# A change to a kernel

A Trainium2 kernel in raw Bass. Each change is traced through the code before it is run; then its result is given, and at the end why.

## The inputs

From the reference program:

~~~python
D_MODEL = 1024
BATCH = 1
SEQ = 256
DEPTH = 2
N_MIXERS = 2
N_ATTN_LAYERS = (DEPTH + 1) // 2
N_GDN_LAYERS = DEPTH // 2
D_FF = 2816
NORM_EPS = 1e-6
ATTN_Q_HEADS = 16
ATTN_KV_HEADS = 4
ATTN_HEAD_DIM = 64
ATTN_GROUP = ATTN_Q_HEADS // ATTN_KV_HEADS
WINDOW = 128
ATTN_BLOCK = 128
ROPE_DIM = ATTN_HEAD_DIM // 4
ROPE_THETA = 500000.0
ATTN_Q_W = ATTN_Q_HEADS * ATTN_HEAD_DIM
ATTN_KV_W = ATTN_KV_HEADS * ATTN_HEAD_DIM
ATTN_IN = ATTN_Q_W + 2 * ATTN_KV_W
GDN_HEADS = 8
GDN_DK = 128
GDN_DV = 128
GDN_CONV = 4
GDN_CHUNK = 64
GDN_QK_W = GDN_HEADS * GDN_DK
GDN_V_W = GDN_HEADS * GDN_DV
GDN_CONV_W = 2 * GDN_QK_W + GDN_V_W
GDN_IN = GDN_CONV_W + GDN_V_W + 2 * GDN_HEADS
kernel_name = "hybrid_swa_sink_gdn_macaron"
_drawn_inputs = setup_inputs
def setup_inputs(seed: int = 0) -> dict:
    key = jax.random.key(seed)
    ks = jax.random.split(key, 24)
    f32 = jnp.float32
    def nrm(k, shape, fan_in):
        return jax.random.normal(k, shape, f32) * (fan_in ** -0.5)
    def gain(k, shape):
        return 1.0 + 0.05 * jax.random.normal(k, shape, f32)
    x = jax.random.normal(ks[0], (BATCH, SEQ, D_MODEL), f32)
    positions = (jnp.arange(SEQ, dtype=jnp.int32)[None, :]
                 + jax.random.randint(ks[1], (BATCH, 1), 0, 4096, dtype=jnp.int32))
    dt = jnp.exp(jax.random.uniform(ks[17], (N_GDN_LAYERS, GDN_HEADS), f32, np.log(1e-3), np.log(1e-1)))
    return {
        "x": x,
        "positions": positions,
        "ffn1_norm": gain(ks[2], (DEPTH, D_MODEL)),
        "ffn1_w_gate_up": nrm(ks[3], (DEPTH, D_MODEL, 2 * D_FF), D_MODEL),
        "ffn1_w_down": nrm(ks[4], (DEPTH, D_FF, D_MODEL), D_FF),
        "mix_norm": gain(ks[5], (DEPTH, D_MODEL)),
        "ffn2_norm": gain(ks[6], (DEPTH, D_MODEL)),
        "ffn2_w_gate_up": nrm(ks[7], (DEPTH, D_MODEL, 2 * D_FF), D_MODEL),
        "ffn2_w_down": nrm(ks[8], (DEPTH, D_FF, D_MODEL), D_FF),
        "attn_w_in": nrm(ks[9], (N_ATTN_LAYERS, D_MODEL, ATTN_IN), D_MODEL),
        "attn_b_in": 0.02 * jax.random.normal(ks[10], (N_ATTN_LAYERS, ATTN_IN), f32),
        "attn_sinks": jax.random.normal(ks[11], (N_ATTN_LAYERS, ATTN_Q_HEADS), f32),
        "attn_w_out": nrm(ks[12], (N_ATTN_LAYERS, ATTN_Q_W, D_MODEL), ATTN_Q_W),
        "attn_b_out": 0.02 * jax.random.normal(ks[13], (N_ATTN_LAYERS, D_MODEL), f32),
        "gdn_w_in": nrm(ks[14], (N_GDN_LAYERS, D_MODEL, GDN_IN), D_MODEL),
        "gdn_conv_w": nrm(ks[15], (N_GDN_LAYERS, GDN_CONV, GDN_CONV_W), GDN_CONV),
        "gdn_A_log": jnp.log(jax.random.uniform(ks[16], (N_GDN_LAYERS, GDN_HEADS), f32, 1.0, 16.0)),
        "gdn_dt_bias": dt + jnp.log(-jnp.expm1(-dt)),
        "gdn_norm_w": gain(ks[18], (N_GDN_LAYERS, GDN_DV)),
        "gdn_w_out": nrm(ks[19], (N_GDN_LAYERS, GDN_V_W, D_MODEL), GDN_V_W),
        "final_norm": gain(ks[20], (D_MODEL,)),
    }
def setup_inputs(seed=0):
    import zlib
    import numpy as np
    out = dict(_drawn_inputs(seed))
    spreads = {}
    factors = {'gdn_norm_w': 2.681}
    for name, (base, spread) in spreads.items():
        noise = np.random.default_rng([zlib.crc32(name.encode()), seed]).standard_normal(out[name].shape)
        drawn = base * np.exp(spread * noise) if base else spread * noise
        out[name] = __import__('jax').numpy.asarray(drawn.astype(out[name].dtype))
    for name, factor in factors.items():
        out[name] = (out[name] * factor).astype(out[name].dtype)
    return out
~~~

## The kernel

This version passes the check below. Parts that the changes do not touch are left out, as marked.

~~~python
from contextlib import ExitStack
import numpy as np
import concourse.bass as bass
from concourse import mybir
ALU = mybir.AluOpType
ACT = mybir.ActivationFunctionType
F32 = mybir.dt.float32
F32R = mybir.dt.float32r
BF16 = mybir.dt.bfloat16
I32 = mybir.dt.int32
AX = mybir.AxisListType.X
P = 128
D = 1024
SEQ = 256
TT = SEQ // P
KT = D // P
DFF = 2816
FC = 256
NCH = DFF // FC
# ... lines 20 to 24 left out
HQ, HKV, DH = 16, 4, 64
# ... lines 26 to 29 left out
GH, DK = 8, 128
HG = 4
NG = GH // HG
CONV = 4
LEVELS = [2, 4, 8, 16, 32, 64]
GU_UNITS = 2 * NCH
DOWN_UNITS = DFF // (2 * P)
FFN_UNITS = GU_UNITS + DOWN_UNITS
ATT_IN_UNITS, OUT_UNITS = 6, D // (2 * P)
GDN_IN_UNITS = 4 * NG * 2
U_FFN = [0] * 4
# ... lines 41 to 45 left out
U_GDN = U_FFN[2] + FFN_UNITS
# ... lines 47 to 77 left out
FILL_NO = [FIRST_FILLS + n + (2 if items[-1] + 2 > Q_STEP else 0) for n, items in enumerate(FILLS)]
OUTS = [(c, t) for c in range(2) for t in range(TT)]
OUT_LAST = [max(i for i, (t1, p) in enumerate(ITEMS) if t1 == t and p // HALF_PAIRS == c) for c, t in OUTS]
OUT_PV = [ITEM_FILL[i] + 1 for i in OUT_LAST]
# ... lines 82 to 92 stand in the diff
PI_BELOW = 3.1415925
INV_FREQ = THETA ** (-np.arange(0, 2 * ROT, 2, dtype=np.float32) / (2 * ROT))
def build(nc, x, positions, ffn1_norm, ffn1_w_gate_up, ffn1_w_down, mix_norm, ffn2_norm,
# ... lines 96 to 98 left out
    with ctx:
        def sb(name, shape, dt=F32, where=ctx):
            return where.enter_context(nc.sbuf_tensor(name, shape, dt))
        def sem(name):
            return ctx.enter_context(nc.semaphore(name))
# ... lines 104 to 110 left out
        y_sb = sb("y_sb", [P, TT, D])
        ident = sb("ident", [P, P])
# ... lines 113 to 159 left out
        with ExitStack() as gdn_mem:
            g_oT_hi = sb("g_oT_hi", [P, KT, SEQ], F32R, gdn_mem)
            g_oT_lo = sb("g_oT_lo", [P, KT, SEQ], F32R, gdn_mem)
            cT = [sb(f"{n}_T", [P, HG, SEQ], F32, gdn_mem) for n in "qkv"]
            v_beta = sb("v_beta", [P, TT, HG, DK], F32, gdn_mem)
            k_dec = sb("k_dec", [P, HG, DK], F32, gdn_mem)
            k_w = sb("k_w", [P, HG, DK], F32, gdn_mem)
            ident_g = sb("ident_g", [P, P], BF16, gdn_mem)
            future = sb("future", [P, P], BF16, gdn_mem)
# ... lines 169 to 175 stand in the diff
            sc = sb("sc", [P, 14, TT, HG], F32, gdn_mem)
            head_vec = sb("head_vec", [P, 3, GH], F32, gdn_mem)
            sb("to_grid_2", [P, 88], F32, gdn_mem)
            with ExitStack() as early:
                wba_hi = sb("wba_hi", [P, KT, P], F32R, early)
                wba_lo = sb("wba_lo", [P, KT, P], F32R, early)
                ba_T = sb("ba_T", [P, SEQ], F32, early)
# ... lines 183 to 192 stand in the diff
        ACC = [(6, 7), (0, 1)]
        GATE_UP = [(6, 7), (0, 1), (2, 3)]
# ... lines 195 to 197 left out
        part_loaded = [[sem(f"part_loaded{u}_{j}") for j in range(4)] for u in range(FIRST)]
# ... lines 199 to 205 left out
        x_loaded = [[sem(f"x_loaded{t}_{half}") for half in range(2)] for t in range(TT)]
# ... lines 207 to 227 left out
        hT_lo_ready = sem("hT_lo_ready")
# ... lines 229 to 254 left out
        ba_psum = sem("ba_psum")
        ba_ready = sem("ba_ready")
# ... lines 257 to 262 left out
        z_silu = sem("z_silu")
        z_ready = sem("z_ready")
        g_fill = sem("g_fill")
        g_evac_act = sem("g_evac_act")
# ... lines 267 to 273 left out
        X_odd = sem("X_odd")
# ... lines 275 to 279 left out
        A_ready = sem("A_ready")
        Aqk_ready = sem("Aqk_ready")
# ... lines 282 to 292 stand in the diff
        W_ready = sem("W_ready")
        S_psum = sem("S_psum")
# ... lines 295 to 303 left out
        y_ready = [[sem(f"y_ready{t}_{half}") for half in range(2)] for t in range(TT)]
        out_stored = sem("out_stored")
        def rounds(eng, f, body):
            if f == 0:
                body(0)
            with eng.Fori(1 if f == 0 else 0, (NCH - 1) // 2) as i:
                body(i)
        def wait_split(eng, u0, i=0):
            eng.wait_ge(split_ready, u0 + 1 + 4 * i)
# ... lines 313 to 319 stand in the diff
        def raw_wait(u0, i):
            return 32 * (u0 // RING + (0 if u0 % RING < FIRST else 1)) + 32 * i
        @block.sync
        def _(sp):
# ... lines 324 to 389 left out
            for t in range(TT):
                for half in range(2):
                    at = slice(half * BANK, (half + 1) * BANK)
                    if (t, half) != (1, 0):
                        sp.wait_ge(y_ready[t][half], 1)
                        sp.dma_start(out[0, t * P:(t + 1) * P, at], y_sb[:, t, at]).then_inc(out_stored, 16)
            sp.wait_ge(out_stored, 16 * 2 * TT)
        @block.gpsimd
        def _(pool):
            steps = [0]
            def after(ins):
                steps[0] += 1
                ins.then_inc(pool_step, 1)
                pool.wait_ge(pool_step, steps[0])
            after(pool.memset(ident[:], 0.0))
            pool.affine_select(ident[:], ident[:], pattern=[[-1, P]], compare_op=ALU.not_equal, fill=1.0,
                               base=0, channel_multiplier=1).then_inc(ident_ready, 1)
# ... lines 407 to 415 left out
            pool.affine_select(score_mask[:, 1, :], score_mask[:, 1, :], pattern=[[-1, P]],
                               compare_op=ALU.is_ge, fill=MASKED, base=0,
                               channel_multiplier=1).then_inc(a_mask, 1)
# ... lines 419 to 446 left out
            pool.wait_ge(unit_done, U_GDN)
# ... lines 448 to 452 left out
            after(pool.memset(upper[:], 1.0))
            pool.affine_select(future[:], future[:], pattern=[[-1, P]], compare_op=ALU.is_ge, fill=-MASKED,
                               base=0, channel_multiplier=1)
            pool.affine_select(upper[:], upper[:], pattern=[[1, P]], compare_op=ALU.is_ge, fill=0.0,
                               base=0, channel_multiplier=-1)
            after(pool.memset(level1[:], 0.0))
            for b in LEVELS:
                pool.memset(level[b][:], 1.0)
# ... lines 461 to 485 stand in the diff
                                       norm_w[:].unsqueeze(1).broadcast_to([P, HG, DK]),
                                       ALU.mult).then_inc(z_ready, 1)
            pool.wait_ge(rstd_ready, RSTD_FINAL + 1)
            pool.wait_ge(xw_ready, 2)
            pool.tensor_scalar(y_sb[:, 0, BANK:D], y_sb[:, 0, BANK:D], rstd[:, 0:1], None,
                               ALU.mult).then_inc(y_ready[0][1], 1)
        @block.scalar
        def _(act):
            def split_hi(u0, i=0):
                act.wait_ge(raw_loaded[u0 % RING], raw_wait(u0, i))
                if u0 >= RING:
                    act.wait_ge(unit_done, u0 - RING + 1 + 4 * i)
                act.activation(w_hi[u0 % RING][:], w_raw[u0 % RING][:], ACT.Copy).then_inc(hi_ready, 1)
            def parts_hi(u0):
                for j in range(4):
                    act.wait_ge(part_loaded[u0][j], 16)
                    at = slice(j * BANK, (j + 1) * BANK)
                    act.activation(w_hi[u0][:, at], w_raw[u0][:, at], ACT.Copy).then_inc(
# ... lines 504 to 509 left out
            def enter_hi(e, ns=range(4)):
                for n in ns:
                    t, half = quarters(e)[n]
                    act.wait_ge(xT_psum, 4 * e + n + 1)
                    for j in range(4):
                        kt = 4 * half + j
                        z = act.activation(xT_hi[:, kt, t * P:(t + 1) * P],
                                           bank[ENTER_BANKS[t] + half][:, j * P:(j + 1) * P], ACT.Copy,
                                           scale=norm_cols[:, norm_col(e, kt):norm_col(e, kt) + 1])
                    z.then_inc(xT_hi_ready, 1)
            def hT_hi_part(f, j, i):
                act.wait_ge(hT_psum, NCH * f + j + 1 + 2 * i)
                act.activation(hT_hi[:, bass.ds((j + 2 * i) * BANK, BANK)], bank[4 + j % 2][:],
                               ACT.Copy).then_inc(hT_hi_ready, 1)
            def gate_chunk(f, j, i, before):
                u, c = U_FFN[f] + 2 * j, NCH * f + j
                act.wait_ge(unit_done, u + 2 + 4 * i)
                for t in range(TT):
                    if c >= 2 or looped(i):
                        act.wait_ge(h_ready, 2 * (c - 2) + t + 1 + 4 * i)
                    act.activation(silu_g[j % 2][:, t, :], bank[gu_banks(j)[t]][:, 0:FC], ACT.Silu,
# ... lines 531 to 537 stand in the diff
                if f == 0:
                    enter_hi(e, range(1, 3))
                    parts_hi(1)
# ... lines 541 to 547 left out
                if f == 3:
                    act.wait_ge(unit_done, U_FFN[3])
                    act.dma_start(final_w[:], final_norm.rearrange("(o n) -> o n", o=1).broadcast_to([P, D])
                                  ).then_inc(final_loaded, 16)
                root(RSTD_FFN[f])
                act.wait_ge(rstd_ready, RSTD_FFN[f])
                gate_chunk(f, 0, 0, False)
                if f == 0:
# ... lines 556 to 562 stand in the diff
                    if u + GU_UNITS + d + RING < U_END:
                        split_hi(u + GU_UNITS + d + RING)
                    if d == 0:
                        hT_hi_part(f, NCH - 1, 0)
            for n, w in enumerate([ffn1_norm, mix_norm, ffn2_norm]):
# ... lines 568 to 572 left out
            act.activation(norm_cols[:], bank[7][:, 0:NORM_ROWS], ACT.Copy).then_inc(cols_ready, 1)
            act.wait_ge(cols_ready, 1)
            act.wait_ge(xT_psum, 1)
            for j in range(4):
                act.activation(xT_hi[:, j, 0:P], bank[FIRST_BANKS[j]][:, 0:P], ACT.Copy,
                               scale=norm_cols[:, norm_col(0, j):norm_col(0, j) + 1]).then_inc(
# ... lines 579 to 581 left out
                act.activation(w_hi[0][:, at], w_raw[0][:, at], ACT.Copy).then_inc(first_hi if j < 3 else hi_ready, 1)
# ... lines 583 to 585 left out
            act.dma_start(b_in[:], attn_b_in[0:1, :].broadcast_to([P, 3 * BANK])).then_inc(a_loaded, 16)
            act.dma_start(b_out[:], attn_b_out[0:1, :].broadcast_to([P, D])).then_inc(a_loaded, 16)
            act.dma_start(sink[:], attn_sinks[0:1, :].broadcast_to([P, HQ])).then_inc(a_loaded, 16)
# ... lines 589 to 597 left out
            def att_evac(f, dst, src):
                act.wait_ge(a_fill, f + 1)
                act.activation(dst, src, ACT.Copy).then_inc(a_evac, 1)
# ... lines 601 to 612 left out
            for s in range(STEPS + 1):
                if s < len(ITEMS):
# ... lines 615 to 620 left out
                    for h in range(2):
                        act.activation(pr[:, h, 0:keys], bank[6 + s % 2][:, h * keys:(h + 1) * keys], ACT.Exp,
                                       scale=DH ** -0.5, bias=sm_nmax[:, s, h:h + 1], accum_out=sm_sum[:, s, h:h + 1])
# ... lines 624 to 633 left out
                for n, (c, t) in enumerate(OUTS):
                    if s == OUT_STEP[n]:
                        act.wait_ge(pv_done, OUT_PV[n])
                        act.activation(a_oT_hi[:, 4 * c:4 * c + 4, t * P:(t + 1) * P],
                                       bank[2 * c + t][:].rearrange("p (k n) -> p k n", k=4),
                                       ACT.Copy).then_inc(o_hi_ready, 1)
# ... lines 640 to 651 left out
            act.wait_ge(unit_done, U_GDN)
            act.dma_start(wba[:], gdn_w_in[0].rearrange("(t p) n -> p t n", p=P)[:, :, 4 * D:4 * D + 2 * GH]
                          ).then_inc(g_loaded, 16)
            act.dma_start(head_vec[:, 0, :], gdn_A_log[0:1, :].broadcast_to([P, GH])).then_inc(g_loaded, 16)
            act.dma_start(head_vec[:, 1, :], gdn_dt_bias[0:1, :].broadcast_to([P, GH])).then_inc(g_loaded, 16)
            act.dma_start(norm_w[:], gdn_norm_w[0:1, :].broadcast_to([P, DK])).then_inc(g_loaded, 16)
# ... lines 658 to 660 left out
            act.activation(wba_hi[:, :, 0:2 * GH], wba[:], ACT.Copy).then_inc(wba_hi_ready, 1)
            def conv(g, part, meanwhile=None):
                n = 4 * g + part
                act.wait_ge(unit_done, U_GDN + 2 * n + 2)
# ... lines 665 to 679 left out
            def squares(g, f, row, signal):
                t = f % 2
                act.wait_ge(g_fill, FILLS_G * g + f + 1)
# ... lines 683 to 686 left out
            def g_copy(g, f, dst):
                act.wait_ge(g_fill, FILLS_G * g + f + 1)
                act.activation(dst, bank[4 + f % 2][:].rearrange("p (h n) -> p h n", h=HG),
                               ACT.Copy).then_inc(g_evac_act, 1)
            def copy(ready, value, dst, b, signal):
                act.wait_ge(ready, value)
                act.activation(dst, bank[b][:].rearrange("p (h n) -> p h n", h=HG), ACT.Copy).then_inc(signal, 1)
            for g in range(NG):
                def b_and_a():
                    act.wait_ge(ba_psum, 1)
                    act.activation(ba_T[:], bank[6][:, 0:SEQ], ACT.Copy).then_inc(ba_ready, 1)
                def k_scaled():
                    act.wait_ge(k_scales, g + 1)
                    for h in range(HG):
                        z = act.activation(k_dec[:, h, :], bank[4][:, h * DK:(h + 1) * DK], ACT.Copy,
                                           scale=gates[:, 4, 0, HG * g + h:HG * g + h + 1])
                    z.then_inc(g_evac_k, 1)
                    for h in range(HG):
                        z = act.activation(k_w[:, h, :], bank[5][:, h * DK:(h + 1) * DK], ACT.Copy,
# ... lines 706 to 712 stand in the diff
                    act.activation(gates[:, 7], gates[:, 0], ACT.Exp, scale=-1.0).then_inc(gate_act, 1)
                    act.activation(gates[:, 8], gates[:, 6], ACT.Exp).then_inc(gate_act, 1)
# ... lines 715 to 721 left out
                for t in range(TT):
                    squares(g, t, 0, g_evac_act)
                for t in range(TT):
                    act.wait_ge(decay_diff, TT * g + t + 1)
                    act.activation(Lm[t][:], Lm[t][:], ACT.Exp, scale=-1.0).then_inc(decay_exp, 1)
                act.activation(spare[:], norm_cols[:, 0:1], ACT.Sqrt)
                for t in range(TT):
                    squares(g, FILL_K + t, 1, kq_ssq)
# ... lines 730 to 737 stand in the diff
                        act.wait_ge(O_final, TT * g)
                    act.activation(y_sb[:, t, 0:HG * DK].rearrange("p (h n) -> p h n", h=HG), bank[t][:].rearrange("p (h n) -> p h n", h=HG),
# ... lines 740 to 755 stand in the diff
                act.activation(spare[:], norm_cols[:, 0:1], ACT.Sqrt)
                copy(U_psum, TT * g + 2, Y[1][:], U_BANK[1], U_ready)
                for t in range(TT):
                    act.wait_ge(O_ready, TT * g + t + 1)
                    for h in range(HG):
                        z = act.activation(AT[t][:, h, :], Lm[t][:, h, :], ACT.Square, accum_out=sc[:, 8, t, h:h + 1])
                    z.then_inc(O_ssq, 1)
                act.wait_ge(o_inv, g + 1)
                act.activation(sc[:, 7], sc[:, 11], ACT.Sqrt).then_inc(o_root, 1)
                split_hi(U_GDN + 8 * g + 10)
                for t in range(TT):
                    act.wait_ge(g_fill, FILLS_G * g + FILL_O + t + 1)
                    act.activation(g_oT_hi[:, HG * g:HG * (g + 1), t * P:(t + 1) * P],
                                   bank[4 + t][:].rearrange("p (h n) -> p h n", h=HG),
                                   ACT.Copy).then_inc(o_hi_ready, 1)
# ... lines 771 to 779 left out
            def final_scale(t, half):
# ... lines 781 to 783 left out
                act.activation(y_sb[:, t, at], y_sb[:, t, at], ACT.Copy,
                               scale=rstd[:, t:t + 1]).then_inc(y_ready[t][half], 1)
# ... lines 786 to 794 left out
            act.dma_start(out[0, P:2 * P, 0:BANK], y_sb[:, 1, 0:BANK]).then_inc(out_stored, 16)
        @block.vector
        def _(dve):
            steps = [0]
            def after(ins):
                steps[0] += 1
                ins.then_inc(vec_step, 1)
                dve.wait_ge(vec_step, steps[0])
            def split_lo(u0, i=0):
                dve.wait_ge(hi_ready, u0 + 1 + 4 * i)
                dve.tensor_tensor(w_lo[u0 % RING][:], w_raw[u0 % RING][:], w_hi[u0 % RING][:].bitcast(F32),
                                  ALU.subtract).then_inc(split_ready, 1)
            def parts_lo(u0):
                for j in range(4):
# ... lines 809 to 813 left out
                    dve.tensor_tensor(w_lo[u0][:, at], w_raw[u0][:, at], w_hi[u0][:, at].bitcast(F32),
                                      ALU.subtract).then_inc(part_split if j < 3 else split_ready, 1)
# ... lines 816 to 838 left out
            def hT_lo_part(f, j, i):
                dve.wait_ge(hT_hi_ready, NCH * f + j + 1 + 2 * i)
                at = bass.ds((j + 2 * i) * BANK, BANK)
                dve.tensor_tensor(hT_lo[:, at], bank[4 + j % 2][:], hT_hi[:, at].bitcast(F32),
                                  ALU.subtract).then_inc(hT_lo_ready, 1)
            def gate_chunk(f, j, i, before):
                u, c = U_FFN[f] + 2 * j, NCH * f + j
                for t in range(TT):
                    dve.wait_ge(silu_ready, 2 * c + t + 1 + 4 * i)
                    if t == 0 and (c >= 2 or looped(i)):
                        dve.wait_ge(hT_psum, c - 1 + 2 * i)
                    dve.scalar_tensor_tensor(h_row[j % 2][:, t, :], bank[gu_banks(j)[t]][:, FC:2 * FC],
                                             rstd[:, t:t + 1], silu_g[j % 2][:, t, :],
# ... lines 852 to 858 stand in the diff
                    for t in range(TT):
                        for half in range(2):
# ... lines 861 to 863 left out
                        dve.tensor_scalar(diag_rstd[:, t, :], ident[:], rstd[:, t:t + 1], None,
# ... lines 865 to 885 left out
            def ffn(f, factor):
                u = U_FFN[f]
                enter(E_FFN[f], factor)
                split_lo(u + RING - 1)
# ... lines 890 to 896 stand in the diff
                    if u + GU_UNITS + d + RING < U_END:
                        split_lo(u + GU_UNITS + d + RING)
                    if d == 0:
                        hT_lo_part(f, NCH - 1, 0)
            dve.wait_ge(cols_ready, 1)
            for j in range(4):
# ... lines 903 to 915 left out
                dve.tensor_tensor(w_lo[0][:, at], w_raw[0][:, at], w_hi[0][:, at].bitcast(F32),
                                  ALU.subtract).then_inc(first_split if j < 3 else split_ready, 1)
# ... lines 918 to 958 left out
            for s in range(STEPS + 1):
# ... lines 960 to 984 left out
                for n, (c, t) in enumerate(OUTS):
                    if s == OUT_STEP[n]:
                        dve.wait_ge(o_hi_ready, n + 1)
                        dst = slice(t * P, (t + 1) * P)
                        dve.tensor_tensor(a_oT_lo[:, 4 * c:4 * c + 4, dst],
                                          bank[2 * c + t][:].rearrange("p (k n) -> p k n", k=4),
                                          a_oT_hi[:, 4 * c:4 * c + 4, dst].bitcast(F32),
                                          ALU.subtract).then_inc(o_lo_ready, 1)
# ... lines 993 to 1003 left out
            dve.tensor_tensor(wba_lo[:, :, 0:2 * GH], wba[:], wba_hi[:, :, 0:2 * GH].bitcast(F32),
                              ALU.subtract).then_inc(wba_ready, 1)
            def conv(g, part, split=True):
                n = 4 * g + part
                for shift in range(1, CONV):
                    for h in range(HG):
# ... lines 1010 to 1018 left out
                        elif h == HG - 1:
                            after(z)
                if part < 2 and split:
                    split_lo(U_GDN + 2 * n + 4)
                    if n:
                        split_lo(U_GDN + 2 * n + 5)
            def gate(ins):
# ... lines 1026 to 1035 stand in the diff
                conv(g, 0)
                if g == 0:
                    dve.wait_ge(dec_psum, 1)
                    dve.wait_ge(g_loaded, 16 * G_LOADS)
                    ba = bank[7][:, 0:TT * P].rearrange("p (t c) -> p t c", t=TT)
                    gate(dve.tensor_tensor(gates[:, 5], ba[:, :, GH:2 * GH],
                                           head_vec[:, 1, :].unsqueeze(1).broadcast_to([P, TT, GH]), ALU.add))
# ... lines 1043 to 1068 left out
                dve.wait_ge(g_evac_act, EVACS_G * g + 2)
# ... lines 1070 to 1072 left out
                dve.reciprocal(sc[:, 2:4], sc[:, 2:4]).then_inc(kq_inv, 1)
# ... lines 1074 to 1078 left out
                for t in range(TT):
                    dve.wait_ge(decay_exp, TT * g + t + 1)
                    dve.wait_ge(KK_psum, TT * g + t + 1)
                    for h in range(HG):
                        z = dve.scalar_tensor_tensor(Y[t][:, h, :], bank[KK_BANK[t]][:, h * P:(h + 1) * P],
                                                     sc[:, 5, t, h:h + 1], Lm[t][:, h, :], ALU.mult, ALU.mult)
                    z.then_inc(A_ready, 1)
# ... lines 1086 to 1094 stand in the diff
                split_lo(U_GDN + 8 * g + 8)
                for t in range(TT):
                    dve.wait_ge(QK_psum, TT * g + t + 1)
                    dve.tensor_tensor(Lm[t][:].rearrange("p h n -> p (h n)"), bank[QK_BANK[t]][:],
                                      Lm[t][:].rearrange("p h n -> p (h n)"), ALU.mult).then_inc(Aqk_ready, 1)
                nl = len(LEVELS)
# ... lines 1101 to 1119 stand in the diff
                dve.wait_ge(QS_psum, g + 1)
                for h in range(HG):
                    z = dve.tensor_scalar(Lm[1][:, h, :], bank[QS_BANK][:, h * P:(h + 1) * P],
# ... lines 1123 to 1126 left out
                dve.tensor_tensor(Lm[1][:].rearrange("p h n -> p (h n)"),
# ... lines 1128 to 1133 left out
                dve.reciprocal(sc[:, 11], sc[:, 10]).then_inc(o_inv, 1)
# ... lines 1135 to 1144 left out
                for t in range(TT):
                    dve.wait_ge(o_hi_ready, 4 + TT * g + t + 1)
                    dst = slice(t * P, (t + 1) * P)
                    dve.tensor_tensor(g_oT_lo[:, HG * g:HG * (g + 1), dst],
                                      bank[4 + t][:].rearrange("p (h n) -> p h n", h=HG),
                                      g_oT_hi[:, HG * g:HG * (g + 1), dst].bitcast(F32),
                                      ALU.subtract).then_inc(o_lo_ready, 1)
# ... lines 1152 to 1157 left out
            def final_weight(t, half):
                at = slice(half * BANK, (half + 1) * BANK)
                dve.tensor_tensor(y_sb[:, t, at], x_sb[:, t, at], final_w[:, at], ALU.mult).then_inc(xw_ready, 1)
# ... lines 1161 to 1185 left out
        def _(pe):
# ... lines 1187 to 1238 left out
            def gate_chunk(f, j, i):
                u, c = U_FFN[f] + 2 * j, NCH * f + j
                if j and (c >= 2 or looped(i)):
                    pe.wait_ge(h_ready, 2 * (c - 1) + 4 * i)
                for kh in range(2):
                    in_unit(u + kh, i, kh, gu_banks(j), E_FFN[f] if j == 0 else None)
# ... lines 1245 to 1277 left out
            def ffn(f, e_next):
                gate_chunk(f, 0, 0)
                if f == 0:
                    pe.wait_ge(conv_loaded, 16)
                    pe.transpose(bank[5][:, 0:CONV_ROWS], conv_rows,
# ... lines 1283 to 1296 stand in the diff
                    pe.transpose(bank[5][:, 0:P], ident[:], ident[:])
            pe.wait_ge(ident_ready, 1)
            warm(14)
            pe.wait_ge(rows_loaded, 16 * 3)
            pe.transpose(bank[7][:, 0:NORM_ROWS], norm_rows, ident[0:NORM_ROWS, 0:NORM_ROWS]).then_inc(cols_psum, 1)
# ... lines 1302 to 1405 left out
            def g_transposes(g, f, source):
                t = f % 2
                if f < 2:
                    if g:
# ... lines 1410 to 1420 stand in the diff
                wait_split(pe, u0)
                if e is not None:
# ... lines 1423 to 1431 left out
                z.then_inc(unit_done, 1)
            def heads(b, a, m, ready=None):
# ... lines 1434 to 1444 stand in the diff
                    g_transposes(g, FILL_O + t, lambda t, h: Lm[t][:, h, :])
            q_T, k_T, v_T = cT
            nl = len(LEVELS)
            for g in range(NG):
                u = U_GDN + 8 * g
# ... lines 1450 to 1492 left out
                for t in range(TT):
                    g_transposes(g, FILL_K + t, lambda t, h: k_T[:, h, tile[t]])
                for t in range(TT):
                    heads(KK_BANK[t], lambda h: k_T[:, h, tile[t]],
# ... lines 1497 to 1499 left out
                for t in range(TT):
                    pe.wait_ge(A_ready, TT * g + t + 1)
# ... lines 1502 to 1543 stand in the diff
                heads(O_BANK[0], lambda h: AqkT[0][:, h, :], lambda h: Y[0][:, h, :]).then_inc(O_psum, 1)
                pe.wait_ge(W_ready, g + 1)
                pe.wait_ge(S_ready, g + 1)
                for h in range(HG):
                    o = bank[U_BANK[1]][:, h * P:(h + 1) * P]
                    pe.matmul(o, XT[1][:, h, :], v_beta[:, 1, h, :], start=True, stop=False)
                    z = pe.matmul(o, X[1][:, h, :], X[0][:, h, :], start=False, stop=True)
                z.then_inc(U_psum, 1)
                heads(QS_BANK, lambda h: q_T[:, h, tile[1]], lambda h: X[0][:, h, :]).then_inc(QS_psum, 1)
                pe.wait_ge(U_ready, TT * g + 2)
                heads(O_BANK[1], lambda h: AqkT[1][:, h, :], lambda h: Y[1][:, h, :]).then_inc(O_psum, 1)
# ... lines 1555 to 1568 left out
_OUT = (1, SEQ, D)
def kernel(**inputs):
# ... lines 1571 to 1574 left out
    for name in _INS:
        a = np.ascontiguousarray(inputs[name])
        arrays[f"in_{name}"] = a
        args.append(nc.dram_tensor(f"in_{name}", a.shape, mybir.dt.from_np(a.dtype), kind="ExternalInput").ap())
    args.append(nc.dram_tensor("out_0", _OUT, F32, kind="ExternalOutput").ap())
# ... lines 1580 to 1582 left out
~~~

## The check

Each version is built for the chip and then run in the instruction-level simulator with its race detector on. The run must end, and the outputs must be finite and agree with the reference within bounds. A version can fail by a data race, a semaphore race, a deadlock, NaN or inf, wrong values, a read of memory that it has not written, or a refusal by the build. The simulator fills memory that was never written with NaN and refuses most reads of bytes that still belong to an earlier tile.

## Change 1, to the kernel above

~~~diff
--- before.py
+++ after.py
@@ -82,11 +82,11 @@
 OUT_STEP = [i + 4 for i in OUT_LAST]
 CONV_BANKS = [(0, 1), (2, 3), (6, 7)]
 R_BANK, KK_BANK, QK_BANK = [0, 1], [2, 3], [6, 7]
-Y_BANK, Z_BANK, ZT_BANK = [2, 3], [6, 0], [7, 1]
+Y_BANK, Z_BANK, XT_BANK = [2, 3], [6, 0], [7, 1]
 U_BANK, O_BANK, W_BANK, S_BANK, QS_BANK = [2, 6], [7, 3], 3, 6, 2
 RHO, RK = 12, 13
-FILL_Q, FILL_K, FILL_A, FILL_X, FILL_AQK, FILL_V, FILL_O, FILLS_G = range(0, 16, 2)
-EVACS_G = 10
+FILL_Q, FILL_K, FILL_A, FILL_XO, FILL_AQK, FILL_V, FILL_X, FILL_O, FILLS_G = range(0, 18, 2)
+EVACS_G = 12
 TWO_PI = 2 * np.pi
 TURN = [6.28125, 0.001935302734375, TWO_PI - 6.28125 - 0.001935302734375]
 ROUND = 12582912.0
@@ -169,7 +169,7 @@
             upper = sb("upper", [P, P], F32, gdn_mem)
             ones = sb("ones", [P, P], F32, gdn_mem)
             level1 = sb("level1", [P, P], F32, gdn_mem)
-            level = {b: sb(f"level{b}", [P, HG * P // 2], F32, gdn_mem) for b in LEVELS}
+            level = {b: sb(f"level{b}", [P, P], F32, gdn_mem) for b in LEVELS}
             AqkT = [sb(f"AqkT{t}", [P, HG, P], F32, gdn_mem) for t in range(TT)]
             norm_w = sb("norm_w", [P, DK], F32, gdn_mem)
             gates = sb("gates", [P, 10, TT, GH], F32, gdn_mem)
@@ -183,10 +183,12 @@
                 wba = sb("wba", [P, KT, 2 * GH], F32, early)
             with ExitStack() as late:
                 Lm = [sb(f"Lm{t}", [P, HG, P], F32, late) for t in range(TT)]
-                AT = [sb(f"AT{t}", [P, HG, P], F32, late) for t in range(TT)]
+                A_odd = [[sb(f"A_odd{t}_{b}", [P, HG * P // 2], F32, late) for b in LEVELS] for t in range(TT)]
                 Y = [sb(f"Y{t}", [P, HG, P], F32, late) for t in range(TT)]
                 X = [sb(f"X{t}", [P, HG, P], F32, late) for t in range(TT)]
                 XT = [sb(f"XT{t}", [P, HG, P], F32, late) for t in range(TT)]
+            AT = [y_sb[:, t, D // 2:D].rearrange("p (h n) -> p h n", h=HG) for t in range(TT)]
+            X_of = [[X[t], Lm[t]] for t in range(TT)]
         bank = [ctx.enter_context(nc.psum_tensor(f"bank{i}", [P, BANK], F32)) for i in range(8)]
         ENTER_BANKS = [4, 2]
         FIRST_BANKS = [4, 0, 1, 3]
@@ -282,11 +284,11 @@
         X_ready = sem("X_ready")
         XT_psum = sem("XT_psum")
         XT_copied = sem("XT_copied")
-        XT_ready = sem("XT_ready")
+        X_kept = sem("X_kept")
+        A_packed = sem("A_packed")
         Y_psum = sem("Y_psum")
         Y_ready = sem("Y_ready")
         Z_psum = sem("Z_psum")
-        ZT_psum = sem("ZT_psum")
         U_psum = sem("U_psum")
         U_ready = sem("U_ready")
         W_psum = sem("W_psum")
@@ -313,7 +315,21 @@
         def block_columns(ap, b, odd):
             return ap.rearrange("p (n h b) -> p n h b", h=2, b=b)[:, :, odd, :]
         def even_odd(ap, odd):
-            return ap.rearrange("p h (n b) -> p h n b", b=2)[:, :, :, odd]
+            return ap.rearrange("p h (n o b) -> p h n o b", o=2, b=2)[:, :, :, :, odd]
+        def flat(heads):
+            return heads[:].rearrange("p h n -> p (h n)")
+        def first_halves(t, odd):
+            return flat(X[t]).rearrange("p (o h n b) -> p h n o b", o=2, h=HG, b=2)[:, :, :, :, odd]
+        def half_of(x, odd):
+            return flat(x)[:, odd * HG * P // 2:(odd + 1) * HG * P // 2]
+        def by_next(ap, b):
+            if b == LEVELS[-1]:
+                return ap.rearrange("p (n b) -> p n b", b=b)
+            return ap.rearrange("p (n o b) -> p n o b", o=2, b=b)
+        def next_halves(x, b, odd):
+            if b == LEVELS[-1]:
+                return block_columns(flat(x), b, odd)
+            return flat(x).rearrange("p (o n h b) -> p n o h b", o=2, h=2, b=b)[:, :, :, odd, :]
         def looped(i):
             return not isinstance(i, int)
         block = ctx.enter_context(nc.Block())
@@ -461,25 +477,42 @@
             after(pool.memset(block_columns(level1[:], 1, 0), -1.0))
             views = [(1, block_columns(level1[:], 1, 0)[:, :, 0], lambda sign: [[2 * sign, P // 2]])]
             for b in LEVELS:
-                views.append((b, level[b][:].rearrange("p (g n b) -> p g n b", g=HG, b=b),
-                              lambda sign, b=b: [[0, HG], [2 * b * sign, P // (2 * b)], [0, b]]))
-            for b, v, pattern in views:
+                views.append((0, level[b][:].rearrange("p (n b) -> p n b", b=b),
+                              lambda sign, b=b: [[b * sign, P // b], [0, b]]))
+            for first, v, pattern in views:
                 z = pool.affine_select(v, v, pattern=pattern(-1), compare_op=ALU.is_ge,
-                                       fill=0.0, base=-b, channel_multiplier=1)
+                                       fill=0.0, base=-first, channel_multiplier=1)
             after(z)
-            for b, v, pattern in views:
+            for (first, v, pattern), last in zip(views, [1] + [b - 1 for b in LEVELS]):
                 z = pool.affine_select(v, v, pattern=pattern(1), compare_op=ALU.is_ge,
-                                       fill=0.0, base=2 * b - 1, channel_multiplier=-1)
+                                       fill=0.0, base=last, channel_multiplier=-1)
             z.then_inc(g_masks, 1)
             pool.wait_ge(g_loaded, 16 * G_LOADS)
+            nl = len(LEVELS)
             for g in range(NG):
                 if g:
                     pool.wait_ge(O_psum, TT * g)
                 else:
                     pool.wait_ge(ba_psum, 1)
                 for t in range(TT):
-                    pool.tensor_copy(even_odd(X[t][:], 1), even_odd(ident[:].unsqueeze(1).broadcast_to([P, HG, P]), 1)
+                    pool.tensor_copy(first_halves(t, 1), even_odd(ident[:].unsqueeze(1).broadcast_to([P, HG, P]), 1)
                                      ).then_inc(X_odd, 1)
+                for n, b in enumerate(LEVELS):
+                    for t in range(TT):
+                        pool.wait_ge(g_evac_act, EVACS_G * g + 2 + t + 1)
+                        pool.tensor_copy(A_odd[t][n][:].rearrange("p (n b) -> p n b", b=b),
+                                         block_columns(AT[t].rearrange("p h n -> p (h n)"), b, 1)).then_inc(A_packed, 1)
+                for n, b in enumerate(LEVELS):
+                    x, y = n % 2, (n + 1) % 2
+                    for t in range(TT):
+                        pool.wait_ge(X_ready, TT * ((nl + 1) * g + n) + t + 1)
+                        if n == 0:
+                            pool.wait_ge(X_odd, TT * g + t + 1)
+                            pool.wait_ge(g_fill, FILLS_G * g + FILL_AQK + t + 1)
+                        else:
+                            pool.wait_ge(X_kept, TT * (nl * g + n - 1) + t + 1)
+                        pool.tensor_copy(next_halves(X_of[t][y], b, 1),
+                                         by_next(half_of(X_of[t][x], 1), b)).then_inc(X_kept, 1)
                 for t in range(TT):
                     pool.wait_ge(z_silu, TT * g + t + 1)
                     pool.tensor_tensor(y_sb[:, t, 0:HG * DK].rearrange("p (h n) -> p h n", h=HG), y_sb[:, t, 0:HG * DK].rearrange("p (h n) -> p h n", h=HG),
@@ -531,7 +564,8 @@
                                    scale=rstd[:, t:t + 1]).then_inc(silu_ready, 1)
                 split_hi(u + 4, i)
                 if before:
-                    hT_hi_part(f, j - 1, i)
+                    hT_hi_part(f, 0, i)
+                    hT_hi_part(f, 1, i)
                 split_hi(u + 5, i)
             def ffn(f):
                 e, u = E_FFN[f], U_FFN[f]
@@ -556,7 +590,7 @@
                     act.wait_ge(cols_psum, 2)
                     act.activation(conv_cols[:], bank[5][:, 0:CONV_ROWS], ACT.Copy).then_inc(conv_cols_ready, 1)
                 def two_chunks(i):
-                    gate_chunk(f, 1, i, True)
+                    gate_chunk(f, 1, i, False)
                     gate_chunk(f, 2, i, True)
                 rounds(act, f, two_chunks)
                 for d in range(DOWN_UNITS - 1):
@@ -706,7 +740,7 @@
                                            scale=sc[:, 6, 1, h:h + 1])
                     z.then_inc(g_evac_k, 1)
                     for t in range(TT):
-                        g_copy(g, FILL_A + t, AT[t][:])
+                        g_copy(g, FILL_A + t, AT[t])
                 conv(g, 0, b_and_a if g == 0 else None)
                 if g == 0:
                     act.wait_ge(gate_dve, 3)
@@ -730,8 +764,11 @@
                 act.wait_ge(kq_inv, g + 1)
                 act.activation(sc[:, RHO:RK + 1], sc[:, 2:4], ACT.Sqrt).then_inc(kq_root, 1)
                 conv(g, 2, k_scaled)
-                for t in range(TT):
-                    g_copy(g, FILL_X + t, XT[t][:])
+                split_hi(U_GDN + 8 * g + 9)
+                for t in range(TT):
+                    act.wait_ge(g_fill, FILLS_G * g + FILL_XO + t + 1)
+                    act.activation(XT[t][:, 0:2, :], bank[4 + t][:, 0:2 * P].rearrange("p (h n) -> p h n", h=2),
+                                   ACT.Copy).then_inc(g_evac_act, 1)
                 act.wait_ge(unit_done, U_GDN + 8 * (g + 1))
                 for t in range(TT):
                     if g:
@@ -740,16 +777,21 @@
                                    ACT.Silu).then_inc(z_silu, 1)
                 for t in range(TT):
                     g_copy(g, FILL_AQK + t, AqkT[t][:])
-                for t in range(TT):
-                    act.wait_ge(g_fill, FILLS_G * g + FILL_V + t + 1)
-                    for h in range(HG):
-                        z = act.activation(v_beta[:, t, h, :], bank[4 + t][:, h * DK:(h + 1) * DK], ACT.Copy,
-                                           scale=sc[:, 4, t, h:h + 1])
-                    z.then_inc(g_evac_act, 1)
-                split_hi(U_GDN + 8 * g + 9)
-                for n in range(1, len(LEVELS)):
+                nl = len(LEVELS)
+                for n in range(1, nl):
                     for t in range(TT):
-                        copy(XT_psum, TT * ((len(LEVELS) - 1) * g + n - 1) + t + 1, XT[t][:], ZT_BANK[t], XT_copied)
+                        act.wait_ge(XT_psum, TT * ((nl - 1) * g + n - 1) + t + 1)
+                        act.activation(XT[t][:, 0:2, :], bank[XT_BANK[t]][:, 0:2 * P].rearrange("p (h n) -> p h n", h=2),
+                                       ACT.Copy).then_inc(XT_copied, 1)
+                    if n <= TT:
+                        t = n - 1
+                        act.wait_ge(g_fill, FILLS_G * g + FILL_V + t + 1)
+                        for h in range(HG):
+                            z = act.activation(v_beta[:, t, h, :], bank[4 + t][:, h * DK:(h + 1) * DK], ACT.Copy,
+                                               scale=sc[:, 4, t, h:h + 1])
+                        z.then_inc(g_evac_act, 1)
+                for t in range(TT):
+                    g_copy(g, FILL_X + t, XT[t][:])
                 copy(U_psum, TT * g + 1, Y[0][:], U_BANK[0], U_ready)
                 copy(W_psum, g + 1, X[1][:], W_BANK, W_ready)
                 copy(S_psum, g + 1, X[0][:], S_BANK, S_ready)
@@ -852,7 +894,8 @@
                                              ALU.mult, ALU.mult).then_inc(h_ready, 1)
                 split_lo(u + 4, i)
                 if before:
-                    hT_lo_part(f, j - 1, i)
+                    hT_lo_part(f, 0, i)
+                    hT_lo_part(f, 1, i)
                 split_lo(u + 5, i)
             def enter(e, factor, scaled=False):
                 if scaled:
@@ -890,7 +933,7 @@
                 dve.wait_ge(rstd_ready, RSTD_FFN[f])
                 gate_chunk(f, 0, 0, False)
                 def two_chunks(i):
-                    gate_chunk(f, 1, i, True)
+                    gate_chunk(f, 1, i, False)
                     gate_chunk(f, 2, i, True)
                 rounds(dve, f, two_chunks)
                 for d in range(DOWN_UNITS - 2):
@@ -1026,10 +1069,6 @@
                 gsteps[0] += 1
                 ins.then_inc(gate_dve, 1)
                 return gsteps[0]
-            def flat(heads):
-                return heads[:].rearrange("p h n -> p (h n)")
-            def narrow(b, size):
-                return bank[b][:, 0:HG * P // 2].rearrange("p (m b) -> p m b", b=size)
             gsteps = [0]
             for g in range(NG):
                 hs = slice(HG * g, HG * (g + 1))
@@ -1086,9 +1125,9 @@
                 for t in range(TT):
                     dve.wait_ge(A_ready, TT * g + t + 1)
                     dve.wait_ge(X_odd, TT * g + t + 1)
-                    after(dve.tensor_tensor(even_odd(X[t][:], 0), even_odd(Y[t][:], 0),
+                    after(dve.tensor_tensor(first_halves(t, 0), even_odd(Y[t][:], 0),
                                             even_odd(level1[:].unsqueeze(1).broadcast_to([P, HG, P]), 0), ALU.mult))
-                    dve.tensor_tensor(even_odd(X[t][:], 0), even_odd(X[t][:], 0),
+                    dve.tensor_tensor(first_halves(t, 0), first_halves(t, 0),
                                       even_odd(ident[:].unsqueeze(1).broadcast_to([P, HG, P]), 0),
                                       ALU.add).then_inc(X_ready, 1)
                 conv(g, 2)
@@ -1101,19 +1140,15 @@
                 for n, b in enumerate(LEVELS):
                     for t in range(TT):
                         dve.wait_ge(Y_psum, TT * (nl * g + n) + t + 1)
-                        dve.tensor_tensor(block_columns(flat(Y[t]), b, 0), narrow(Y_BANK[t], b),
-                                          level[b][:].rearrange("p (m b) -> p m b", b=b),
+                        dve.tensor_tensor(Y[t][:, 0:2, :],
+                                          bank[Y_BANK[t]][:, 0:2 * P].rearrange("p (h n) -> p h n", h=2),
+                                          level[b][:].unsqueeze(1).broadcast_to([P, 2, P]),
                                           ALU.mult).then_inc(Y_ready, 1)
+                    x, y = n % 2, (n + 1) % 2
                     for t in range(TT):
-                        if n < nl - 1:
-                            dve.wait_ge(Z_psum, TT * ((nl - 1) * g + n) + t + 1)
-                            dve.tensor_tensor(block_columns(flat(X[t]), b, 0), block_columns(flat(X[t]), b, 0),
-                                              narrow(Z_BANK[t], b), ALU.subtract).then_inc(X_ready, 1)
-                        else:
-                            dve.wait_ge(ZT_psum, TT * g + t + 1)
-                            dve.tensor_tensor(
-                                block_columns(flat(XT[t]), b, 1)[0:b], block_columns(flat(XT[t]), b, 1)[0:b],
-                                narrow(ZT_BANK[t], b)[0:b], ALU.subtract).then_inc(XT_ready, 1)
+                        dve.wait_ge(Z_psum, TT * (nl * g + n) + t + 1)
+                        dve.tensor_tensor(next_halves(X_of[t][y], b, 0), by_next(half_of(X_of[t][x], 0), b),
+                                          by_next(bank[Z_BANK[t]][:, 0:2 * P], b), ALU.subtract).then_inc(X_ready, 1)
                 split_lo(U_GDN + 8 * g + 9)
                 dve.wait_ge(O_psum, TT * g + 1)
                 dve.tensor_copy(Lm[0][:].rearrange("p h n -> p (h n)"), bank[O_BANK[0]][:]).then_inc(O_ready, 1)
@@ -1283,14 +1318,15 @@
                                  ident[0:CONV_ROWS, 0:CONV_ROWS]).then_inc(cols_psum, 1)
                 def two_chunks(i):
                     gate_chunk(f, 1, i)
+                    gate_chunk(f, 2, i)
                     h_transposes(f, 0, i)
-                    gate_chunk(f, 2, i)
                     h_transposes(f, 1, i)
                 rounds(pe, f, two_chunks)
                 for d in range(DOWN_UNITS):
                     out_unit(U_FFN[f] + GU_UNITS, d, DOWN_UNITS, hT,
                              lambda kt, t: pe.wait_ge(hT_lo_ready, NCH * f + kt // 2 + 1), e_next)
                     if d == 1:
+                        pe.wait_ge(hT_lo_ready, NCH * f + NCH - 2)
                         h_transposes(f, NCH - 1, 0)
             def warm(count):
                 for n in range(count):
@@ -1410,11 +1446,11 @@
                         pe.wait_ge(o_lo_ready, 4 + TT * (g - 1) + t + 1)
                 elif f < FILL_A:
                     pe.wait_ge(g_evac_act, EVACS_G * g + t + 1)
-                elif f < FILL_X:
+                elif f < FILL_XO:
                     pe.wait_ge(g_evac_k, TT * g + t + 1)
                 else:
-                    pe.wait_ge(g_evac_act, EVACS_G * g + 2 + (f - FILL_X) + 1)
-                for h in range(HG):
+                    pe.wait_ge(g_evac_act, EVACS_G * g + 2 + (f - FILL_XO) + 1)
+                for h in range(2 if f // TT == FILL_XO // TT else HG):
                     z = pe.transpose(bank[4 + t][:, h * P:(h + 1) * P], source(t, h), ident[:])
                 z.then_inc(g_fill, 1)
             def channel_unit(u0, kh, banks, e=None):
@@ -1434,11 +1470,12 @@
                 for h in range(HG):
                     z = pe.matmul(bank[b][:, h * P:(h + 1) * P], a(h), m(h), start=True, stop=True)
                 return z
-            def half_heads(to, a, m, b, odd):
-                for h in range(HG):
-                    z = pe.matmul(bank[to][:, h * P // 2:(h + 1) * P // 2].rearrange("p (n b) -> p n b", b=b),
-                                  a[:, h, :], block_columns(m[:, h, :], b, odd), start=True, stop=True)
+            def pairs(to, a, m):
+                for p in range(HG // 2):
+                    z = pe.matmul(bank[to][:, p * P:(p + 1) * P], a(p), m(p), start=True, stop=True)
                 return z
+            def pair(ap, p):
+                return ap[:, p * P:(p + 1) * P]
             def o_transposes(g):
                 for t in range(TT):
                     pe.wait_ge(O_final, TT * g + t + 1)
@@ -1502,42 +1539,47 @@
                     g_transposes(g, FILL_A + t, lambda t, h: Y[t][:, h, :])
                 in_unit(u + 7, 0, 1, (0, 1))
                 for t in range(TT):
-                    pe.wait_ge(X_ready, 2 * nl * g + t + 1)
-                    g_transposes(g, FILL_X + t, lambda t, h: X[t][:, h, :])
+                    pe.wait_ge(X_ready, TT * (nl + 1) * g + t + 1)
+                    pe.wait_ge(X_odd, TT * g + t + 1)
+                    g_transposes(g, FILL_XO + t, lambda t, p: pair(half_of(X[t], 1), p))
                 pe.wait_ge(conv_sum, HG * (3 * g + 3))
                 for t in range(TT):
                     heads(QK_BANK[t], lambda h: q_T[:, h, tile[t]],
                           lambda h: k_T[:, h, tile[t]]).then_inc(QK_psum, 1)
                 for n, b in enumerate(LEVELS):
                     for t in range(TT):
-                        pe.wait_ge(X_ready, 2 * nl * g + 2 * n + t + 1)
-                        half_heads(Y_BANK[t], AT[t], X[t], b, 0).then_inc(Y_psum, 1)
+                        x = X_of[t][n % 2]
+                        pe.wait_ge(X_ready, TT * ((nl + 1) * g + n) + t + 1)
+                        pe.wait_ge(A_packed, TT * (nl * g + n) + t + 1)
                         if n:
-                            for h in range(HG):
-                                z = pe.transpose(bank[ZT_BANK[t]][:, h * P:(h + 1) * P], X[t][:, h, :], ident[:])
+                            pe.wait_ge(X_kept, TT * (nl * g + n - 1) + t + 1)
+                        pairs(Y_BANK[t], lambda p: pair(A_odd[t][n], p), lambda p: pair(half_of(x, 0), p)).then_inc(Y_psum, 1)
+                        if n:
+                            for p in range(HG // 2):
+                                z = pe.transpose(bank[XT_BANK[t]][:, p * P:(p + 1) * P], pair(half_of(x, 1), p), ident[:])
                             z.then_inc(XT_psum, 1)
                     if n == 0:
                         for t in range(TT):
                             pe.wait_ge(Aqk_ready, TT * g + t + 1)
                             g_transposes(g, FILL_AQK + t, lambda t, h: Lm[t][:, h, :])
+                        pe.wait_ge(z_silu, TT * (g + 1))
+                    elif n <= TT:
                         pe.wait_ge(conv_ready, 3 * g + 3)
-                        for t in range(TT):
-                            g_transposes(g, FILL_V + t, lambda t, h: v_T[:, h, tile[t]])
-                        pe.wait_ge(z_silu, TT * (g + 1))
+                        g_transposes(g, FILL_V + n - 1, lambda t, h: v_T[:, h, tile[t]])
                     for t in range(TT):
                         if n == 0:
                             pe.wait_ge(g_evac_act, EVACS_G * g + 4 + t + 1)
                         else:
                             pe.wait_ge(XT_copied, TT * ((nl - 1) * g + n - 1) + t + 1)
-                        pe.wait_ge(Y_ready, 2 * nl * g + 2 * n + t + 1)
-                        if n < nl - 1:
-                            half_heads(Z_BANK[t], XT[t], Y[t], b, 0).then_inc(Z_psum, 1)
-                        else:
-                            half_heads(ZT_BANK[t], Y[t], XT[t], b, 1).then_inc(ZT_psum, 1)
-                pe.wait_ge(XT_ready, TT * g + 1)
+                        pe.wait_ge(Y_ready, TT * (nl * g + n) + t + 1)
+                        pairs(Z_BANK[t], lambda p: XT[t][:, p, :], lambda p: Y[t][:, p, :]).then_inc(Z_psum, 1)
+                for t in range(TT):
+                    pe.wait_ge(X_ready, TT * ((nl + 1) * g + nl) + t + 1)
+                    pe.wait_ge(X_kept, TT * (nl * g + nl - 1) + t + 1)
+                    g_transposes(g, FILL_X + t, lambda t, h: X[t][:, h, :])
+                pe.wait_ge(g_evac_act, EVACS_G * (g + 1) - 1)
+                heads(U_BANK[0], lambda h: XT[0][:, h, :], lambda h: v_beta[:, 0, h, :]).then_inc(U_psum, 1)
                 pe.wait_ge(g_evac_act, EVACS_G * (g + 1))
-                heads(U_BANK[0], lambda h: XT[0][:, h, :], lambda h: v_beta[:, 0, h, :]).then_inc(U_psum, 1)
-                pe.wait_ge(XT_ready, TT * (g + 1))
                 heads(W_BANK, lambda h: k_w[:, h, :], lambda h: XT[1][:, h, :]).then_inc(W_psum, 1)
                 pe.wait_ge(U_ready, TT * g + 1)
                 heads(S_BANK, lambda h: k_dec[:, h, :], lambda h: Y[0][:, h, :]).then_inc(S_psum, 1)
~~~

### Trace

1. Hunks in diff order.
 - Constants: `ZT_BANK` renamed `XT_BANK` [7, 1]; fills become Q0 K2 A4 XO6 AQK8 V10 X12 O14, `FILLS_G`=16; `EVACS_G`=12.
 - SBUF: `level[b]` 1024 to 512 bytes; `AT` moves into `y_sb[:, t, 512:1024]`; 12 `A_odd` tiles of 1024 bytes; `X_of` = [X, Lm].
 - Semaphores: `XT_ready` and `ZT_psum` go, `X_kept` and `A_packed` come.
 - View helpers.
 - Pool: block-diagonal masks, permuted `X_odd`, A packing, odd-half moves.
 - ACT and DVE FFN: both hT parts after chunk 2.
 - ACT GDN: half-width XT copies, V evacuation moved, `split_hi(+9)` earlier, a final FILL_X copy.
 - DVE: masked Y, ping-pong subtract.
 - PE: FFN order, `pairs`, last level uniform.

2. Fill and evacuation counts. On ACT, `g_evac_act` rises for Q 2, A 2, XO 2, AQK 2, V0, V1, X 2: 12 per group, matching `EVACS_G`. Q counts 1-2, A 3-4, XO 5-6, AQK 7-8, V 9-10, X 11-12. The PE wait `2 + (f - FILL_XO) + 1` gives XO0→3 (A0), AQK0→5 (XO0), V0→7, X0→9, O0→11. Each names the previous evacuation of bank 4+t. PE emits fills in numeric order, V0 at n=1 and V1 at n=2. Counts agree.

3. Is the permuted layout consistent? `first_halves` addresses o·256+h·64+n·2+b; `even_odd` reads column 4n+2o+b. Half 0 therefore holds the even 2-blocks, 64 columns per head, and half 1 the odd ones. Both views are [128, 4, 32, 2], three free dims. The Trainium skill's page on DVE operands and state names the tensor_tensor layout as three 3-D patterns, and its SBUF page counts partitions apart from the step pairs, so these fit.

4. Level b arithmetic. `A_odd[t][n]` packs the odd b-blocks of AT: 256 columns, head-major. A pair is two heads. `pairs(Y_BANK...)` gives [odd row of two heads, even column of two heads]. The mask keeps bn ≤ c ≤ bn+b-1, from bases 0 and b-1: packed odd block m against packed even block m. Cross-head products are finite and multiplied by zero; at b=64 the two diagonal blocks are the two heads. Z contracts transposed odd X with block-diagonal Y, so only the proper X22·A21·X11 remains, and it is subtracted from half 0. Is level 1's mask altered? Its base stays -1, then 1, as `2 * b - 1` gave for b=1.

5. Repacking. Block m of a half goes to half m%2, position m//2, sub-block `odd`. `by_next` has n=m//2, o=m%2; `next_halves` writes o·256+n·2b+odd·b. At b=2, m=3 even goes to 256+4, which is where level 4 wants odd block 1. At b=32 each source half has 8 blocks, so n=4, one per head. At b=64 `block_columns(flat, 64, odd)` restores the ordinary layout. Ping-pong: n=0 X→Lm, n=1 Lm→X, n=5 Lm→X. The final transposes read `X[t]`. Correct.

6. Could the first write of Lm overtake Aqk? Pool at n=0 waits `g_fill` at AQK+t+1. DVE waits Z_psum, issued on PE behind the AQK transposes; the TensorE page says matmuls complete in program order. At the tail, `tensor_copy(Lm[0])` waits O_psum, behind PE's `X_kept` waits for both t, so Pool's last reads of Lm are finished too.

7. Reads at a middle level, n=3, t=0, g=0. PE waits X_ready 7, A_packed 7, X_kept 5. DVE has made X_ready 1-2 initially, then two per level, so 7 is level 2's t=0 result. Pool's X_kept 5 is level 2, t=0. Both sub-blocks are present before the Y matmul and transpose. DVE's subtract waits Z_psum 7, which follows those PE waits, so its read of half 0 covers Pool's bytes. Pool waits X_ready 7 and X_kept 5 itself, which also orders its earlier write by semaphore. For g=1, strides 14, 12 and 12 match `(nl + 1)` and `nl`.

8. Overwrites. DVE at n writes the buffer read at n-1 by Pool: PE's `X_kept` wait for n-1 precedes Z(n). Pool at n writes what PE and DVE read at n-1: X_ready(n) follows Z(n-1) and DVE's own read. At g=1, Pool waits O_psum 2 before touching X, after U, QS and S use on PE. No gap.

9. PSUM. Bank 0 (Z, t=1) and bank 1 (XT, t=1) held z; PE waits `z_silu, TT * (g + 1)` before the first Z, and XT comes only at n=1. Banks 6 and 7 held QK; Aqk_ready is waited for both. Y banks 2 and 3 held KK; DVE read them before X_ready. XT banks are reused after XT_copied, Z banks after X_ready, Y banks likewise. U in bank 2 and W in 3 come after the last X_ready.

10. XT and Y in SBUF. ACT rewrites `XT[t][:, 0:2]` after XT_psum(n), which PE issues after Z(n-1). At n=0 PE waits evacuations 5 and 6, which are XO. The whole XT is written by FILL_X; U waits 11 (X0 and both V), W waits 12. Only written parts are read.

11. AT in `y_sb`. Silu z lives in columns 0:512, AT in 512:1024. Pool packs after evacuation 3+t. ACT's later Square scratch write to AT follows O_ready, far behind A_packed waits on PE. Final writers of half 1 follow the GDN output. Earlier uses of `y_sb` in left-out lines are not seen.

12. SBUF reuse. `early` ends at 4096+4096+1024+512=9728. `A_odd` spans 4096-16384 of the same region; its first write follows A's evacuation, well after the `ba` work. Growth is 12288-4096-3072=5120 bytes; the total cannot be formed from printed lines.

13. Does moving `split_hi(+9)` hang ACT? If RING is 4, as the `4 * i` strides suggest, it needs unit_done U+6, already waited by conv part 2, and the raw load of that slot, freed by DVE's split of U+5 before conv part 2. DVE's later `split_lo(+8)` needs only hi_ready U+9. No cycle. Pool's z multiply now waits for all levels, but no level needs z_ready.

14. FFN. PE: chunk 1, chunk 2, transposes 0 and 1. DVE chunk 2 at f=0 waits hT_psum 1 before overwriting `h_row[0]`; PE's chunk 2 matmuls wait h_ready 2 (chunk 0) and units that are split during chunk 0, so transpose 0 is reached. ACT's silu for chunk 2 waits h_ready from chunk 0. Both hT parts come after that silu, needing hT_psum 1 and 2, and transpose 1 needs only chunk 1. Is chunk 3 safe? It writes `h_row[1]` after hT_psum 2. Units for chunk 3 are split during chunk 1. Last trip i=4 transposes chunks 8 and 9; chunk 10 is transposed at d==1 after hT_lo_ready 9, so bank 4 is evacuated. The conv copy from bank 5 precedes chunk 1's silu on ACT, hence transpose 1.

15. Weighing. The riskiest new access is Pool writing odd sub-blocks into a buffer that PE and DVE still read at the previous level; `pool.wait_ge(X_ready, TT * ((nl + 1) * g + n) + t + 1)` closes it. No fault was found. What remains is the unseen SBUF total and hidden users of `y_sb`. The version is expected to pass.

Verdict before the run: it passes the check (chance of passing: 86 in 100).

### Result

The version passed the check. It also gave the right result on a Trainium2 chip.

## Why change 1 passed

A near version failed with a data race:

~~~text
RaceCondition: Single-core race (core 0)
WRITE(X0) without proper synchronization with prior op WRITE(ba_T) which is Activation instruction #413, but this WRITE is only synchronized with Activation instructions through #406.
Prior Instruction I-1608 : ACT Activation wait:S[ba_psum]>=1 out=[dt.float32@ba_T_set:[[256, 128], [1, 256]]] in=[dt.float32@bank6_set:[[512, 128], [1, 256]], 0, 1, 0] func=ActivationFunctionType.Copy  update:S[ba_ready]++1
Current Instruction I-725 :  PL TensorCopy wait:S[ba_psum]>=1 out=[dt.float32@X0_set+1:[[512, 128], [2, 128], [256, 2]]] in=[dt.float32@ident_set+1:[[128, 128], [0, 4], [2, 64]]]  update:S[X_odd]++1
~~~

From that version to this one:

~~~diff
--- before.py
+++ after.py
@@ -184,8 +184,8 @@
             with ExitStack() as late:
                 Lm = [sb(f"Lm{t}", [P, HG, P], F32, late) for t in range(TT)]
+                A_odd = [[sb(f"A_odd{t}_{b}", [P, HG * P // 2], F32, late) for b in LEVELS] for t in range(TT)]
                 Y = [sb(f"Y{t}", [P, HG, P], F32, late) for t in range(TT)]
                 X = [sb(f"X{t}", [P, HG, P], F32, late) for t in range(TT)]
                 XT = [sb(f"XT{t}", [P, HG, P], F32, late) for t in range(TT)]
-                A_odd = [[sb(f"A_odd{t}_{b}", [P, HG * P // 2], F32, late) for b in LEVELS] for t in range(TT)]
             AT = [y_sb[:, t, D // 2:D].rearrange("p (h n) -> p h n", h=HG) for t in range(TT)]
             X_of = [[X[t], Lm[t]] for t in range(TT)]
~~~

The place that could most easily break is which late tile reuses the `early` bytes. From the region's start, `wba_hi` takes 0–4096, `wba_lo` 4096–8192, `ba_T` 8192–9216 and `wba` 9216–9728.

Pool's first write of `X[0]`, the `X_odd` copy of group 0, waits only `pool.wait_ge(ba_psum, 1)`. ACT writes `ba_T` after that same signal, so nothing orders the two. They must lie in different bytes.

Here `A_odd` is allocated straight after `Lm` and fills 4096–16384, so `Y` starts at 16384 and `X` at 20480, clear of `early`. `A_odd` covers `ba_T` safely because its first write waits `g_evac_act` 3, an ACT signal issued after ACT's `ba_T` write and after ACT's `g_fill` wait for PE's A transposes, which PE issues after its reads of `ba_T`.

In the near version `A_odd` came last, so `X0` fell on 8192–10240, over `ba_T`. The message names that pair: `WRITE(X0)` against `WRITE(ba_T)`, both with `wait:S[ba_psum]>=1`. In the kernel before the change, `AT` stood in that place and put `X` at 12288.

The deciding rule comes from the code's allocation order and from the message: bytes reused by another engine need a semaphore path from the last access to the new write.

The trace in hindsight. The forecast was right. Step 12 came nearest: it totalled `early` at 9728, placed `A_odd` at 4096-16384 and tied its first write to A's evacuation. Those numbers hold on recount. It never placed `X`, whose first Pool write waits only `ba_psum`, so the risk shown by the near run was passed over; step 8 examined that write only for g=1. 

The result settles step 12's unformed space total and step 11's hidden users of `y_sb`, as far as one passing run can. Step 13 rested on a guess, RING being 4, and steps 11 and 12 on left-out lines.

To carry over. When a change reorders or resizes tiles in a region that reuses an earlier scope's bytes, recompute every tile's offset. For each that overlaps, check that its first writer waits on the last access to the old bytes, not merely on a signal that access also waits for.
